# A change to a kernel

A Trainium2 kernel in raw Bass. Each change is traced through the code before it is run; then its result is given, and at the end why.

## The inputs

From the reference program:

~~~python
D_MODEL = 1024
BATCH = 1
SEQ = 128
DEPTH = 2
DEC_BATCH = 1
DEC_SEQ = 512
PAST_LEN = 128
GRID_W = 64
N_BRANCH = 4
BRANCH_W = 256
CONV_W = 3
GQA_HEADS = 4
GQA_KV_HEADS = 2
GQA_GROUP = GQA_HEADS // GQA_KV_HEADS
GQA_HEAD_DIM = 64
RET_HEADS = 4
RET_KEY_DIM = 64
RET_VAL_DIM = 64
RET_CHUNK = 128
DIFF_HEADS = 4
DIFF_HEAD_DIM = 32
Q_BLOCK = 128
ROPE_THETA = 10000.0
EPS = 1e-6
GQA_Q_W = GQA_HEADS * GQA_HEAD_DIM
GQA_KV_W = GQA_KV_HEADS * GQA_HEAD_DIM
RET_QK_W = RET_HEADS * RET_KEY_DIM
RET_V_W = RET_HEADS * RET_VAL_DIM
DIFF_QK_W = DIFF_HEADS * 2 * DIFF_HEAD_DIM
DIFF_V_W = DIFF_HEADS * 2 * DIFF_HEAD_DIM
IN_WIDTHS = (
    BRANCH_W, BRANCH_W, BRANCH_W, BRANCH_W,
    GQA_Q_W, GQA_KV_W, GQA_KV_W, BRANCH_W,
    RET_QK_W, RET_QK_W, RET_V_W, BRANCH_W,
    DIFF_QK_W, DIFF_QK_W, DIFF_V_W, BRANCH_W,
)
IN_W = sum(IN_WIDTHS)
kernel_name = "hybrid_prefix_diffusion_step"
~~~

The reference program's inputs, by name, type and shape:

~~~text
x_prompt: float32 [1, 128, 1024]
x_sample: float32 [1, 512, 1024]
cache_gqa_k: float32 [1, 2, 128, 2, 64]
cache_gqa_v: float32 [1, 2, 128, 2, 64]
cache_diff_k: float32 [1, 2, 128, 4, 2, 32]
cache_diff_v: float32 [1, 2, 128, 4, 64]
state_ret: float32 [1, 2, 2, 4, 64, 64]
c: float32 [1, 1024]
c_ctx: float32 [1024]
w_ada: float32 [2, 1024, 3072]
b_ada: float32 [2, 3072]
norm_gain: float32 [2, 1024]
w_in: float32 [2, 1024, 3840]
conv_w: float32 [2, 3, 256]
gqa_q_gain: float32 [2, 64]
gqa_k_gain: float32 [2, 64]
ret_decay: float32 [2, 2, 4]
diff_lambda: float32 [2, 4, 32]
diff_norm_gain: float32 [2, 64]
w_branch: float32 [2, 4, 256, 1024]
w_mgate: float32 [2, 1024, 4096]
w_out: float32 [2, 1024, 1024]
final_gain: float32 [1024]
~~~

## The kernel

This version passes the check below. Parts that the changes do not touch are left out, as marked.

~~~python
import math
from contextlib import ExitStack
import concourse.bass as bass
import concourse.mybir as mybir
from concourse.alu_op_type import AluOpType as ALU
ACT = mybir.ActivationFunctionType
AX = mybir.AxisListType
F32 = mybir.dt.float32
F32R = mybir.dt.float32r
P = 128
DM = 1024
KT = DM // P
DEPTH = 2
NT = 5
TOK = NT * P
HALF = TOK // 2
GRID_W = 64
CW = 256
WK = KT + 2
EPS = 1e-6
KEYS = 5 * P
CTX_KEYS = 5
O_SCALE = 2.0 ** -30
LAMBDA_INIT = [0.8 - 0.6 * math.exp(-0.3 * l) for l in range(DEPTH)]
A_BG, A_CG, A_IN, A_GATE = 0, 256, 512, 768
B_Q, B_KV, B_GATE = 1024, 1280, 1536
C_Q, C_K, C_V, C_GATE = 1792, 2048, 2304, 2560
D_Q, D_K, D_V, D_GATE = 2816, 3072, 3328, 3584
R_GAIN, R_BADA, R_CONV, R_CTX, R_C, R_END = 0, 16, 64, 76, 84, 92
C_ID, C_ONE, C_RF, C_GF, C_RB, C_GB, C_POS, C_HALF, C_END = 0, 128, 256, 384, 512, 640, 768, 772, 780
# ... lines 31 to 37 stand in the diff
def spread(main, side):
    out, at = [], 0
    for i, m in enumerate(main):
        out += m
        upto = (i + 1) * len(side) // len(main)
        for s in side[at:upto]:
            out += s
        at = upto
    return out
# ... lines 47 to 49 left out
    for g, _, steps in sorted(rows, key=lambda r: (r[0], r[1])):
        out[g] += steps
    return out
# ... lines 53 to 59 stand in the diff
    parts = 2 if br == "D" else 1
    for t in range(NT):
        for h in range(4):
            if br == "D" and h % 2 == 0:
                rows.append((g, 6, [Step("cat", l=l, br=br, what="q", t=t, part=h // 2)]))
                rows.append((g + 1, 0, [Step("turn", l=l, br=br, what="q", t=t, part=h // 2)]))
            if br == "B" and h == 0:
                rows.append((g, 6, [Step("cat", l=l, br=br, what="q", t=t, part=0)]))
                rows.append((g + 1, 0, [Step("turn", l=l, br=br, what="q", t=t, part=0)]))
            if br == "D" and t > 0:
                rows.append((g + 2, 9, [Step("map", l=l, br=br, t=t, h=h, comps=[0])]))
                rows.append((g + 3, 9, [Step("map", l=l, br=br, t=t, h=h, comps=[1])]))
                e = g + 3
                g += 2
            else:
                rows.append((g + 2, 9, [Step("map", l=l, br=br, t=t, h=h, comps=list(range(parts)))]))
                e = g + 2
                g += 1
            if br == "D":
                rows.append((e + 1, 8, [Step("comb", l=l, br=br, t=t, h=h)]))
                rows.append((e + 2, 1, [Step("pt", l=l, br=br, t=t, h=h)]))
                rows.append((e + 3, 2, [Step("pv", l=l, br=br, t=t, h=h)]))
                e += 3
            else:
                rows.append((e + 1, 1, [Step("pt", l=l, br=br, t=t, h=h)]))
                rows.append((e + 2, 2, [Step("pv", l=l, br=br, t=t, h=h)]))
                e += 2
            if h == 3:
                rows.append((e + 1, 7, [Step("onorm", l=l, br=br, t=t)]))
                rows.append((e + 2, 3, [Step("yturn", l=l, br=br, t=t)]))
    return staged(rows)
def retention_groups(l):
    rows = []
    for t in range(NT):
        rows.append((t, 5, [Step("kdecay", l=l, t=t)]))
        rows.append((t + 1, 0, [Step("delta", l=l, t=t)]))
    rows.append((NT + 1, 0, [Step("scan", l=l)]))
    g = NT
    for t in range(NT):
        rows.append((g, 6, [Step("qdecay", l=l, t=t)]))
        rows.append((g + 1, 3, [Step("rturn", l=l, t=t)]))
        rows.append((g + 2, 2, [Step("rscore", l=l, t=t)]))
        rows.append((g + 3, 1, [Step("rout", l=l, t=t)]))
        rows.append((g + 3, 7, [Step("onorm", l=l, br="C", t=t)]))
        rows.append((g + 4, 0, [Step("yturn", l=l, br="C", t=t)]))
        g += 2
    return staged(rows)
def make_plan():
    plan = []
    ada_left = {l: [Step("ada", l=l, c=c) for c in range(12)] for l in range(DEPTH)}
    n_chunk = [0]
    def chunk(l, src, col, branch=None):
        c = Step("split", l=l, n=n_chunk[0], src=src, col=col, branch=branch)
        n_chunk[0] += 1
# ... lines 114 to 120 stand in the diff
        phases = []
        def tok(src, col, dest):
            c = chunk(l, src, col)
            return c, [[Step("ztok", l=l, n=c.n, t=t, dest=dest)] for t in range(NT)]
# ... lines 125 to 133 left out
        p2 = [feat(D_GATE, "gate"), feat(A_CG, "cg"), feat(A_IN, "in"), feat(A_GATE, "agate"), feat(A_BG, "bg")]
        p3 = [gates(0, 0, q) for q in range(4)]
        p4 = [tok("w_in", B_KV, "bkv"), tok("w_in", B_Q, "bq"), feat(B_GATE, "gate")]
        p5 = [gates(3, 1, q) for q in range(4)]
        p6 = [tok("w_in", C_K, "ck"), tok("w_in", C_Q, "cq"), tok("w_in", C_V, "cv"), feat(C_GATE, "gate")]
        p7 = [gates(1, 2, q) for q in range(4)]
        p8 = [gates(2, 3, q) for q in range(4)]
        p9 = []
        for q in range(4):
# ... lines 143 to 180 stand in the diff
        u = units(p8)
# ... lines 182 to 215 stand in the diff
    pieces_of, es_turn, head_to, qslot_sc, last_big = {}, {}, {}, {}, {}
    raw_free = []
    for s in plan:
        k = s.kind
        s.before = dict(n)
# ... lines 221 to 268 left out
        if k in ("turn", "pt", "hturn", "rturn"):
            s.tp = n["tp"]
            s.tp_act = n["tp"]
            s.tp_h = n["hturn"]
# ... lines 273 to 279 stand in the diff
            s.sc = n["sc"]
            s.sc_exp, s.sc_sm = n["exps"], n["rscore"]
            n["sc"] += 1
# ... lines 283 to 325 left out
        if k in ("hstat", "onorm", "xout", "vec"):
            if k == "hstat" or (k == "onorm" and s.br != "B") or (k == "xout" and s.l == DEPTH - 1) or (k == "vec" and s.br == "B"):
                n["pow"] += 1
# ... lines 329 to 341 stand in the diff
            o_last[s.t % 2] = s.to + 1
# ... lines 343 to 350 stand in the diff
def build(nc, t_in, t_out, x_mid):
    plan = make_plan()
    ctx = ExitStack()
    with ctx:
        def sb(name, shape, dt=F32):
            return ctx.enter_context(nc.sbuf_tensor(name, shape, dt))
        def bank(name, cols=512):
            return ctx.enter_context(nc.psum_tensor(name, [P, cols], F32))
        def sem(name):
            return ctx.enter_context(nc.semaphore(name))
        h_hi = sb("h_hi", [P, KT, TOK], F32R)
        h_lo = sb("h_lo", [P, KT, TOK], F32R)
        w_raw = sb("w_raw", [P, 2, WK, CW])
        w_hi = sb("w_hi", [P, 2, WK, CW], F32R)
        w_lo = sb("w_lo", [P, 2, WK, CW], F32R)
        merged = sb("merged", [P, KT, TOK])
# ... lines 367 to 370 left out
        work = sb("work", [P, 4 * TOK + 2 * TOK + 1024])
        y_hi = sb("y_hi", [P, 2, TOK], F32R)
        y_lo = sb("y_lo", [P, 2, TOK], F32R)
        gy = sb("gy", [P, 2, TOK])
# ... lines 375 to 380 stand in the diff
        mask = sb("mask", [P, DEPTH, 4, P])
        rope_b = sb("rope_b", [P, 4, 2, 64])
        rope_d = sb("rope_d", [P, 4, 2, 32])
        cols = sb("cols", [P, R_END])
        cond = sb("cond", [P, KT, 2])
        mod = sb("mod", [P, DEPTH, 24, 2])
# ... lines 387 to 391 left out
        dq = sb("dq", [P, DEPTH, 4, 2])
        dk = sb("dk", [P, DEPTH, 4, 2])
# ... lines 394 to 396 left out
        rs = sb("rs", [P, 8])
        ssum = sb("ssum", [P, 8])
# ... lines 399 to 403 left out
        ident, ones = cst[:, 0:P], cst[:, P:2 * P]
        E, PT, CAT = 0, 4 * TOK, 6 * TOK
        catb = work[:, CAT:CAT + 1024]
        x_res = [za[:, 0:2, :].rearrange("p a b -> p (a b)"), za[:, 2:4, :].rearrange("p a b -> p (a b)"),
                 zv[:, 0:4, :].rearrange("p a b -> p (a b)"), work[:, E:E + 1024],
                 work[:, E + 1024:E + 2048]]
# ... lines 410 to 418 stand in the diff
        kdec = work[:, PT:PT + 512].rearrange("p (h a n) -> p h a n", h=4, a=2)
        smask = work[:, PT + 512:PT + 1024].rearrange("p (h n) -> p h n", h=4)
        G = [bank("G0"), bank("G1")]
        BK = bank("BK")
        S = bank("S", 1024)
# ... lines 424 to 430 stand in the diff
        bk_done, bk_evac, tg_used = sem("bk_done"), sem("bk_evac"), sem("tg_used")
        tp_done, tp_evac, h_half = sem("tp_done"), sem("tp_evac"), sem("h_half")
        to_done, to_evac = sem("to_done"), sem("to_evac")
        sc_done, max_ready, exp_done, sm_done, comb_done = sem("sc_done"), sem("max_ready"), sem("exp_done"), sem("sm_done"), sem("comb_done")
        cat_hi, cat_lo, src_ready = sem("cat_hi"), sem("cat_lo"), sem("src_ready")
        pow_ask, pow_done = sem("pow_ask"), sem("pow_done")
        sq_done, xn_done = sem("sq_done"), sem("xn_done")
        hh_done, hl_done = sem("hh_done"), sem("hl_done")
        y_ready, yh_done, yl_done = sem("y_ready"), sem("yh_done"), sem("yl_done")
        mh_done, ml_done = sem("mh_done"), sem("ml_done")
# ... lines 441 to 447 stand in the diff
        counts = plan[-1].total
        x_tile = lambda l, t: (x_mid[t * P:(t + 1) * P, :] if l else
# ... lines 450 to 456 stand in the diff
                vec_index[(s.l, s.br, s.t)] = len(vec_index) + 1
        on_index, yt_index = {}, {}
        for s in plan:
            if s.kind == "onorm" and s.br != "B":
# ... lines 461 to 483 left out
        def _(pool):
# ... lines 485 to 493 left out
            pool.dma_start(za[R_C:R_END, 0, 0:P], t_in["c"].rearrange("b (r c) -> (b r) c", c=P)).then_inc(params_in, 16)
            pool.dma_start(qk_gain[:, :, 0, :], t_in["gqa_q_gain"].partition_broadcast(P)).then_inc(params_in, 16)
            pool.dma_start(qk_gain[:, :, 1, :], t_in["gqa_k_gain"].partition_broadcast(P)).then_inc(params_in, 16)
            pool.dma_start(d_gain[:, :, :], t_in["diff_norm_gain"].partition_broadcast(P)).then_inc(params_in, 16)
            pool.dma_start(rb[:, 0:256], t_in["diff_lambda"].rearrange("l a d -> (l a d)").partition_broadcast(P)).then_inc(params_in, 16)
            pool.dma_start(lg[:, :, :, :].rearrange("p l a h -> p (l a h)"),
# ... lines 500 to 513 stand in the diff
                        pool.dma_start(kc[:, :], t_in["cache_diff_k"][0, s.l].rearrange("t h c d -> t (h c d)")).then_inc(cache_in, 16)
                        pool.dma_start(zv[:, NT, :], t_in["cache_diff_v"][0, s.l].rearrange("t h d -> t (h d)")).then_inc(cache_in, 16)
                if s.kind == "ztok" and s.t == 0:
                    if s.dest in ("dk", "dv"):
# ... lines 518 to 545 left out
                if s.kind == "delta" and s.t == 0:
                    pool.wait_ge(to_evac, s.to + 1)
                    for d in range(2):
                        pool.dma_start(t_out["state"][0, s.l, d].rearrange("h k v -> k h v"), ctx_state[64 * d:64 * d + 64, :, :]).then_inc(cache_out, 16)
                if s.kind == "xload":
                    pool.wait_ge(to_evac, s.before["to"])
# ... lines 552 to 557 stand in the diff
                    pool.wait_ge(mh_done, KT * (s.l + 1))
                    pool.dma_start(final_gain, t_in["final_gain"].partition_broadcast(P)).then_inc(gain_in, 16)
                if s.kind == "xout":
                    if s.l == DEPTH - 1:
                        pool.wait_ge(pow_ask, s.pow)
                        pool.tensor_tensor(rs[:, s.t:s.t + 1], st[:, s.t:s.t + 1], neg_half[:, 0:1], ALU.pow).then_inc(pow_done, 1)
                    if s.l < DEPTH - 1:
# ... lines 565 to 572 stand in the diff
                c = catb.rearrange("p (m a b d) -> p m a b d", m=8, a=2, b=2)
                if what == "k":
                    x = src.rearrange("p (m d) -> p m d", m=8).unsqueeze(2).broadcast_to([P, 8, 2, 32])
# ... lines 576 to 589 left out
        def cat_tile(s):
            return s.t if s.what == "q" else 0 if s.kt == CTX_KEYS else s.kt
        def e_slot(i):
            return work[:, E + (i % 4) * TOK:E + (i % 4 + 1) * TOK]
        def p_slot(i):
# ... lines 595 to 605 stand in the diff
            steps = [0]
            def after(ins):
                steps[0] += 1
                ins.then_inc(act_step, 1)
                act.wait_ge(act_step, steps[0])
# ... lines 611 to 617 left out
            pos = za[:, 2, 0:4]
# ... lines 619 to 633 left out
            for s in plan:
                k = s.kind
                if k == "split":
                    act.wait_ge(raw_in[s.slot], s.raw_target)
                    if s.n >= 2:
                        act.wait_ge(big_done, s.used_big)
                        if s.used_bk:
                            act.wait_ge(bk_done, s.used_bk)
# ... lines 642 to 659 stand in the diff
                        ins = nc.scalar.activation(hf[s.t % 2][:, kt * P:(kt + 1) * P], TP[:, kt * P:(kt + 1) * P], ACT.Identity,
                                                   scale=gs[:, kt, c:c + 1], bias=mod[:, s.l, kt, c:c + 1])
                    ins.then_inc(tp_evac, 1)
                    act.wait_ge(tp_evac, s.tp + 1)
                    act.wait_ge(h_half, done + 1)
                    if s.big0:
                        act.wait_ge(big_done, s.big0)
                    nc.scalar.activation(h_hi[:, :, s.t * P:(s.t + 1) * P], hf[s.t % 2].rearrange("p (k n) -> p k n", k=KT),
                                         ACT.Copy).then_inc(hh_done, 1)
# ... lines 669 to 682 stand in the diff
                        act.wait_ge(yl_done, s.before["ysplit"])
                    if k == "gate" or s.dest in ("gate", "agate"):
                        if s.tg >= 2:
                            act.wait_ge(tg_used, s.tg - 1)
                    act.wait_ge(big_done, s.big + 1)
# ... lines 688 to 697 left out
                    elif k == "zfeat":
                        half = slice(s.half * HALF, (s.half + 1) * HALF)
# ... lines 700 to 710 left out
                    elif (s.br, cat_tile(s)) == ("D", 0):
# ... lines 712 to 717 left out
                elif k == "turn":
                    act.wait_ge(tp_done, s.tp + 1)
                    if s.what == "k":
                        act.wait_ge(sc_done, s.before["sc"])
                        m = 8 if s.br == "D" else 4
                        nc.scalar.activation(k_stack[:, 0:m, s.kt * P:(s.kt + 1) * P], TP[:, 0:m * P].rearrange("p (m n) -> p m n", m=m),
                                             ACT.Copy).then_inc(tp_evac, 1)
                    else:
                        act.wait_ge(sc_done, s.q_free)
                        nc.scalar.activation(q_stack[:, s.qs % 2, :, :], TP[:, 0:512].rearrange("p (m n) -> p m n", m=4),
                                             ACT.Copy).then_inc(tp_evac, 1)
                elif k == "map":
                    act.wait_ge(max_ready, s.map + 1)
                    for i, c in enumerate(s.comps):
                        if s.e_free[i]:
                            act.wait_ge(tp_done, s.e_free[i])
                        col = (s.es + i) % 8
                        if s.t == 0:
                            src, dst = S[:, 512 * i:512 * i + P], e_slot(s.es + i)[:, 0:P]
                        else:
                            src = S[:, :].rearrange("p (a n) -> p a n", a=2)[:, :, 0:HALF]
                            dst = e_slot(s.es + i).rearrange("p (a n) -> p a n", a=2)
                        nc.scalar.activation(dst, src, ACT.Exp, bias=neg_max[:, col:col + 1],
                                             accum_out=e_sum[:, col:col + 1]).then_inc(exp_done, 1)
# ... lines 742 to 751 left out
                elif k == "ysplit":
                    if s.br == "A":
                        act.wait_ge(y_ready, 2 * (s.l + 1))
                    else:
                        act.wait_ge(to_evac, s.before["to"])
                    act.wait_ge(bk_done, s.before["bk"])
                    nc.scalar.activation(y_hi[:, :, :], y_source(s.br), ACT.Copy).then_inc(yh_done, 1)
                elif k == "msplit":
                    act.wait_ge(tg_used, s.before["tg"])
# ... lines 761 to 770 stand in the diff
            def after(*ins):
                for i in ins:
                    i.then_inc(dve_step, 1)
                steps[0] += len(ins)
                dve.wait_ge(dve_step, steps[0])
# ... lines 776 to 814 left out
            for s in plan:
                k = s.kind
                if k == "split":
                    for i, (a, b) in enumerate(s.parts):
                        dve.wait_ge(hi_done, s.piece + i + 1)
                        V.tensor_tensor(w_lo[:, s.n % 2, a:b, :], w_raw[:, s.slot, a:b, :], w_hi[:, s.n % 2, a:b, :].bitcast(F32),
# ... lines 821 to 832 stand in the diff
                    dve.wait_ge(pow_done, s.pow - 1)
                    dve.wait_ge(sq_done, s.l * NT + s.t + 1)
# ... lines 835 to 848 stand in the diff
                                              mod[:, s.l, kt, c:c + 1], ALU.mult, ALU.add)
                    ins.then_inc(h_half, 1)
                    dve.wait_ge(hh_done, done + 1)
                    V.tensor_tensor(h_lo[:, :, s.t * P:(s.t + 1) * P], hf[s.t % 2].rearrange("p (k n) -> p k n", k=KT),
                                    h_hi[:, :, s.t * P:(s.t + 1) * P].bitcast(F32), ALU.subtract).then_inc(hl_done, 1)
                elif k == "zfeat" and s.dest in ("gate", "agate"):
                    half = slice(s.half * HALF, (s.half + 1) * HALF)
# ... lines 856 to 859 left out
                elif k == "branch":
                    half = slice(s.half * HALF, (s.half + 1) * HALF)
# ... lines 862 to 869 left out
                    else:
                        V.scalar_tensor_tensor(out=t_, in0=t_, scalar=1.0, in1=BK[:, 0:HALF], op0=ALU.add,
                                               op1=ALU.mult).then_inc(bk_evac, 1)
                        dve.wait_ge(bk_evac, s.before["bkd"] + 1)
                        dve.wait_ge(tg_used, s.tg)
                        V.tensor_tensor(merged[:, s.j, half], merged[:, s.j, half], t_, ALU.add).then_inc(tg_used, 1)
                elif k == "conv":
                    dve.wait_ge(big_evac, s.before["big_act"])
# ... lines 878 to 890 stand in the diff
                elif k == "ysplit":
                    dve.wait_ge(yh_done, s.before["ysplit"] + 1)
# ... lines 893 to 952 left out
                elif k == "onorm" and s.br != "B":
# ... lines 954 to 962 left out
                    ins = V.tensor_tensor(o, o, rs[:, 0:4].unsqueeze(2).broadcast_to([P, 4, 64]), ALU.mult)
                    if s.br == "D":
                        after(ins)
                        ins = V.tensor_tensor(o, o, d_gain[:, s.l:s.l + 1, :].broadcast_to([P, 4, 64]), ALU.mult)
# ... lines 967 to 977 left out
                elif k == "delta":
                    dve.wait_ge(tp_done, s.before["tp"])
                    dve.wait_ge(to_done, s.to + 1)
                    src = TO[:, 0:256].rearrange("p (h n) -> p h n", h=4)
# ... lines 982 to 989 left out
                elif k == "scan":
                    dve.wait_ge(state_in, 32 * (s.l + 1))
                    dve.wait_ge(to_evac, s.before["to"])
                    for i in range(3):
                        for a, at, to in ((0, i, i + 1), (64, 3 - i, 2 - i)):
                            tmp = ra[a:a + 64, 0:256].rearrange("p (h n) -> p h n", h=4)
                            after(V.tensor_tensor(tmp, states[a:a + 64, at, :, :], cd[a:a + 64, s.l, :].unsqueeze(2).broadcast_to([64, 4, 64]), ALU.mult))
                            ins = V.tensor_tensor(states[a:a + 64, to, :, :], states[a:a + 64, to, :, :], tmp, ALU.add)
# ... lines 998 to 1012 left out
                elif k == "rout":
                    dve.wait_ge(to_done, s.to + 1)
# ... lines 1015 to 1021 stand in the diff
                    ins.then_inc(diag_done, 1)
                elif k == "gturn":
                    dve.wait_ge(tp_done, s.before["tp"])
                    dve.wait_ge(to_done, s.to + 1)
                    V.tensor_copy(gate_bc[:, s.k // 2, 512 * (s.k % 2):512 * (s.k % 2 + 1)], TO[:, 0:512]).then_inc(to_evac, 1)
# ... lines 1027 to 1029 left out
                elif k == "out":
# ... lines 1031 to 1035 left out
                    half = slice(s.q * CW, (s.q + 1) * CW)
# ... lines 1037 to 1049 left out
        def _(pe):
            mm = nc.tensor.matmul
# ... lines 1052 to 1056 left out
            pe.wait_ge(consts_in, 80)
            pe.wait_ge(params_in, 160)
            nc.tensor.transpose(TP[:, 0:R_END], za[0:R_END, 0, 0:P], ident[0:R_END, 0:R_END]).then_inc(setup_pe, 1)
# ... lines 1060 to 1079 stand in the diff
                        order = [(h_hi, w_hi), (h_lo, w_hi), (h_hi, w_lo)]
                    else:
# ... lines 1082 to 1097 stand in the diff
                    if s.bk_tg:
                        pe.wait_ge(tg_used, s.bk_tg)
                    pe.wait_ge(yl_done, s.before["ysplit"])
                    half = slice(s.half * HALF, (s.half + 1) * HALF)
# ... lines 1102 to 1106 left out
                    ins.then_inc(bk_done, 1)
                if k == "ada":
                    if s.bk_evac:
                        pe.wait_ge(bk_evac, s.bk_evac)
# ... lines 1111 to 1126 stand in the diff
                    pe.wait_ge(cat_lo, s.cat)
                    for i in range(8 if (s.what, s.br) == ("k", "D") else 4):
                        ins = nc.tensor.transpose(TP[:, i * P:(i + 1) * P], catb[:, i * P:(i + 1) * P], ident)
                    ins.then_inc(tp_done, 1)
                elif k == "map":
# ... lines 1132 to 1136 left out
                    for i, comp in enumerate(s.comps):
                        if s.t == 0:
                            outs = [(S[:, 512 * i:512 * i + P], slice(CTX_KEYS * P, (CTX_KEYS + 1) * P))]
                        else:
                            outs = [(S[:, 0:HALF], slice(0, HALF)), (S[:, 512:512 + HALF], slice(HALF, TOK))]
# ... lines 1142 to 1180 left out
                elif k == "rturn":
                    tp_free(s)
                    pe.wait_ge(qdec_done, NT * s.l + s.t + 1)
                    for i in range(8):
                        src = catb[:, i * P:(i + 1) * P] if i < 4 else za[:, s.t, (i - 4) * P:(i - 3) * P]
# ... lines 1186 to 1239 left out
def kernel(**inputs):
# ... lines 1241 to 1248 left out
    x_mid = nc.dram_tensor("x_mid", (NT * P, DM), F32, kind="Internal").ap()
# ... lines 1250 to 1252 left out
~~~

## The check

Each version is built for the chip and then run in the instruction-level simulator with its race detector on. The run must end, and the outputs must be finite and agree with the reference within bounds. A version can fail by a data race, a semaphore race, a deadlock, NaN or inf, wrong values, a read of memory that it has not written, or a refusal by the build. The simulator fills memory that was never written with NaN and refuses most reads of bytes that still belong to an earlier tile.

## Change 1, to the kernel above

~~~diff
--- before.py
+++ after.py
@@ -31,7 +31,8 @@
 ROPE_B, ROPE_D = 4 * 2 * 64, 4 * 2 * 32
 class Step:
     def __init__(self, kind, l=0, br="", t=0, h=0, n=0, kt=0, what="", part=0, comps=(), src="", col=0, branch=None,
-                 c=0, blk=0, half=0, j=0, pi=0, dest="", b=0, k=0, q=0):
+                 c=0, blk=0, half=0, j=0, pi=0, dest="", b=0, k=0, q=0, of=None):
+        self.of = of
         self.kind, self.l, self.br, self.t, self.h, self.n, self.kt = kind, l, br, t, h, n, kt
         self.what, self.part, self.comps, self.src, self.col, self.branch = what, part, comps, src, col, branch
         self.c, self.blk, self.half, self.j, self.pi, self.dest, self.b, self.k, self.q = c, blk, half, j, pi, dest, b, k, q
@@ -53,7 +54,7 @@
 def attention_groups(l, br):
     rows = []
     g = 0
-    for i, kt in enumerate([CTX_KEYS, 0, 1, 2, 3, 4]):
+    for i, kt in enumerate([0, CTX_KEYS, 1, 2, 3, 4]):
         rows.append((g + i, 5, [Step("cat", l=l, br=br, what="k", kt=kt)]))
         rows.append((g + i + 1, 0, [Step("turn", l=l, br=br, what="k", kt=kt)]))
     g = 7
@@ -114,7 +115,8 @@
         return c
     for l in range(DEPTH):
         if l == 0:
-            plan += ada_left[0][:8]
+            for s in ada_left[0][:8]:
+                plan += [s, Step("adat", l=0, c=s.c)]
             later = ada_left[0][8:] + ada_left[1]
         else:
             later = ada_left[1][12:]
@@ -143,38 +145,43 @@
             c = chunk(l, "w_out", q * CW)
             p9.append((c, [[Step("out", l=l, n=c.n, t=t, q=q)] for t in range(NT)]))
         def units(ch):
-            return [[("chunk", c)] * (k == 0) + u for c, us in ch for k, u in enumerate(us)]
+            out = []
+            for c, us in ch:
+                for k, u in enumerate(us):
+                    out += [[("chunk", c)] * (k == 0) + [Step("pass", l=l, n=c.n, q=0, of=u[0])], [Step("pass", l=l, n=c.n, q=1, of=u[0])], u]
+            return out
         body = []
         u = units(p1)
-        body += [Step("hstat", l=l, t=0), Step("hstat", l=l, t=1), Step("hturn", l=l, t=0)]
+        flat = lambda groups: [s for g in groups for s in g]
+        if l == 0:
+            body += [Step("hstat", l=l, t=t) for t in range(3)] + [Step("hturn", l=l, t=0), Step("hstat", l=l, t=3)]
+            for t in range(NT):
+                if t + 1 < NT:
+                    body += [Step("hturn", l=l, t=t + 1)]
+                if t == 0:
+                    body += [Step("hstat", l=l, t=4)]
+                body += flat(u[3 * t:3 * t + 3])
+        else:
+            body += [Step("hturn", l=l, t=3)] + flat(u[0:3]) + [Step("hturn", l=l, t=4)] + flat(u[3:15])
         for t in range(NT):
-            if t + 1 < NT:
-                body += [Step("hturn", l=l, t=t + 1)]
-                if t + 2 < NT:
-                    body += [Step("hstat", l=l, t=t + 2)]
-            body += u[t]
-        body += u[5]
-        for t in range(4):
-            body += u[6 + t] + [Step("vec", l=l, br="D", t=t)]
-        body += [Step("vec", l=l, br="D", t=4)]
+            body += flat(u[15 + 3 * t:18 + 3 * t]) + [Step("vec", l=l, br="D", t=t)]
         dg = attention_groups(l, "D")
-        m = u[10:] + units(p2) + units(p3)
-        pos = 5 + 16
-        m[pos] = m[pos] + [Step("conv", l=l, b=0)]
-        m[pos + 1] = m[pos + 1] + [Step("conv", l=l, b=1)]
-        m[pos + 3] = m[pos + 3] + [Step("convend", l=l, b=0), Step("convend", l=l, b=1), Step("ysplit", l=l, br="A")]
+        m = u[30:] + units(p2) + units(p3)
+        pos = 3 * (5 + 16)
+        for i in range(8):
+            m[pos + 1 + i] = m[pos + 1 + i] + [Step("conv", l=l, b=i // 4, part=i % 4)]
+        m[pos + 11] = m[pos + 11] + [Step("convend", l=l, b=0), Step("convend", l=l, b=1), Step("ysplit", l=l, br="A")]
         body += spread(m, dg)
         u = units(p4)
         u[0] = u[0] + [Step("ysplit", l=l, br="D")]
-        body += sum(u[:5], [])
-        for t in range(4):
-            body += u[5 + t] + [Step("vec", l=l, br="B", t=t)]
-        body += u[9] + [Step("vec", l=l, br="B", t=4)]
-        body += spread(u[10:] + units(p5), attention_groups(l, "B"))
+        body += flat(u[:15])
+        for t in range(NT):
+            body += flat(u[15 + 3 * t:18 + 3 * t]) + [Step("vec", l=l, br="B", t=t)]
+        body += spread(u[30:] + units(p5), attention_groups(l, "B"))
         u = units(p6)
         u[0] = u[0] + [Step("ysplit", l=l, br="B")]
-        body += sum(u[:15], [])
-        body += spread(u[15:] + units(p7), retention_groups(l))
+        body += flat(u[:45])
+        body += spread(u[45:] + units(p7), retention_groups(l))
         side = [[Step("ysplit", l=l, br="C"), Step("xload", l=l)]]
         for k in range(4):
             side += [[Step("gdiag", l=l, k=k)], [Step("gturn", l=l, k=k)]]
@@ -182,34 +189,41 @@
         body += side[0] + spread(u, side[1:])
         for kt in range(KT):
             body += [Step("msplit", l=l, kt=kt)]
-        body += sum(units(p9), [])
+        u = units(p9)
+        body += flat(u[:45])
         for t in range(NT):
-            body += [Step("xout", l=l, t=t)]
+            body += flat(u[45 + 3 * t:48 + 3 * t])
+            body += [Step("xout", l=l, t=t)] + ([Step("hstat", l=l + 1, t=t)] if l + 1 < DEPTH else [])
+            if l + 1 < DEPTH and t >= 2:
+                body += [Step("hturn", l=l + 1, t=t - 2)]
         chunks = [e[1] for e in body if isinstance(e, tuple)]
         nxt = {c.n: d for c, d in zip(chunks, chunks[1:])}
         out, lead, seen, since = [], [chunks[0]], 0, 0
-        big = ("ztok", "zfeat", "gate", "out")
-        current = None
+        current = due = None
         for e in body:
             if isinstance(e, tuple):
                 current = e[1]
                 continue
             out.append(e)
-            if e.kind in big and current is not None:
+            if e.kind == "pass" and current is not None:
                 if current.n in nxt:
                     out.append(nxt[current.n])
                 current = None
+            if e.kind == "pass" and due:
+                out.append(due)
+                due = None
             if e.kind == "zfeat" or e.kind == "branch":
                 since += 1
                 if since >= 4 and later:
                     out.append(later.pop(0))
+                    due = Step("adat", l=out[-1].l, c=out[-1].c)
                     since = 0
         assert not later
         plan += lead + out
     return number(plan)
 def number(plan):
     n = dict.fromkeys(("big", "big_act", "out", "bk", "merge2", "tg", "tp", "hturn", "to", "sc", "maps", "exps", "rscore",
-                       "pieces", "raw", "pow", "es", "head", "comb", "cat", "hstat", "ysplit", "msplit", "mod",
+                       "adat", "pieces", "raw", "pow", "es", "head", "comb", "cat", "hstat", "ysplit", "msplit", "mod",
                        "qturn", "kdecay", "qdecay", "rt", "ada", "adaev", "used", "gturn", "vec", "store", "bkd"), 0)
     raw_total = [0, 0]
     chunk_big, chunk_bk = {}, {}
@@ -273,7 +287,7 @@
             n["tp"] += 1
         if k == "hturn":
             n["hturn"] += 1
-        if k in ("pv", "yturn", "delta", "rout", "gturn"):
+        if k in ("pv", "yturn", "delta", "rout", "gturn", "adat"):
             s.to = n["to"]
             n["to"] += 1
         if k in ("map", "rscore"):
@@ -329,13 +343,13 @@
                 s.pow = n["pow"]
             if k in ("hstat", "vec"):
                 n[k] += 1
-        if k == "ysplit":
-            n["ysplit"] += 1
+        if k in ("ysplit", "adat"):
+            n[k] += 1
         if k in ("msplit", "kdecay", "qdecay"):
             n[k] += 1
     o_last = {}
-    layer_big = {}
-    pows = {}
+    outs = {(s.l, s.t): s.big + 1 for s in plan if s.kind == "out"}
+    pows, turned = {}, {}
     for s in plan:
         s.total = n
         if s.kind == "yturn":
@@ -343,8 +357,10 @@
         if s.kind in ("pv", "rout"):
             s.o_free = o_last.get(s.t % 2, 0)
         if s.kind == "hturn":
-            s.big0 = layer_big.setdefault(s.l, s.before["big"])
+            s.big0 = outs.get((s.l - 1, s.t), 0)
             s.pow = pows[(s.l, s.t)]
+            s.tp_slot = turned.get((s.l, s.t - 2), turned.get((s.l - 1, s.t + 2), 0))
+            turned[(s.l, s.t)] = s.tp + 1
         if s.kind == "hstat":
             pows[(s.l, s.t)] = s.pow
     return plan
@@ -375,6 +391,7 @@
         tg = sb("tg", [P, 2, HALF])
         ra = sb("ra", [P, 512])
         rb = sb("rb", [P, 512])
+        ada_rows = sb("ada_rows", [2, CW])
         o_s = sb("o_s", [P, 2, 256])
         cst = sb("cst", [P, 256])
         neg_half = sb("neg_half", [P, 8])
@@ -410,9 +427,10 @@
         gate_bc = work[:, PT:PT + 2048].rearrange("p (c n) -> p c n", c=2)
         gdiag = ra[:, :].rearrange("p (k n) -> p k n", k=4)
         final_gain = merged[:, 0:2, :].rearrange("p a b -> p (a b)")[:, 0:DM]
-        xs = [work[:, E:E + 1024], work[:, E + 1024:E + 2048]]
-        hf = [merged[:, 0:2, :].rearrange("p a b -> p (a b)")[:, 0:DM],
-              merged[:, 2:4, :].rearrange("p a b -> p (a b)")[:, 0:DM]]
+        mflat = merged[:, :, :].rearrange("p a b -> p (a b)")
+        xn = [mflat[:, 0:DM], mflat[:, DM:2 * DM]]
+        hf = [mflat[:, 2 * DM:3 * DM], mflat[:, 3 * DM:4 * DM]]
+        squares = mflat[:, 4 * DM:5 * DM]
         rt = work[:, E:E + 1024].rearrange("p (k n) -> p k n", k=8)
         states = work[:, E + 1024:E + 2048].rearrange("p (c h n) -> p c h n", c=4, h=4)
         ctx_state = work[:, E + 2048:E + 2304].rearrange("p (h n) -> p h n", h=4)
@@ -424,7 +442,7 @@
         TP = bank("TP", 1024)
         TO = bank("TO")
         raw_in = [sem("raw_in0"), sem("raw_in1")]
-        params_in, consts_in, cache_in, x_in, xr_in = sem("params_in"), sem("consts_in"), sem("cache_in"), [sem("x_in0"), sem("x_in1")], sem("xr_in")
+        params_in, consts_in, cache_in, x_in, xr_in = sem("params_in"), sem("consts_in"), sem("cache_in"), [sem(f"x_in{t}") for t in range(NT)], sem("xr_in")
         state_in, gain_in = sem("state_in"), sem("gain_in")
         hi_done, lo_done = sem("hi_done"), sem("lo_done")
         big_done, big_evac, out_evac = sem("big_done"), sem("big_evac"), sem("out_evac")
@@ -441,7 +459,7 @@
         onorm_done = sem("onorm_done")
         kdec_done, qdec_done, scan_done = sem("kdec_done"), sem("qdec_done"), sem("scan_done")
         diag_done, gbc_done = sem("diag_done"), sem("gbc_done")
-        x_added, x_new, stored, cache_out = sem("x_added"), sem("x_new"), sem("stored"), sem("cache_out")
+        x_added, x_new, stored, cache_out = sem("x_added"), sem("x_new"), [sem(f"stored{t}") for t in range(NT)], sem("cache_out")
         dve_step, act_step, pool_step = sem("dve_step"), sem("act_step"), sem("pool_step")
         setup_act, setup_dve, setup_pe, mod_done = sem("setup_act"), sem("setup_dve"), sem("setup_pe"), sem("mod_done")
         vec_done = sem("vec_done")
@@ -450,7 +468,6 @@
                                t_in["x_prompt"][0] if t == 0 else t_in["x_sample"][0, (t - 1) * P:t * P, :])
         y_tile = lambda t: t_out["y_prompt"][0] if t == 0 else t_out["y_sample"][0, (t - 1) * P:t * P, :]
         x_mid_tile = lambda t: x_mid[t * P:(t + 1) * P, :]
-        hturn_tp = {(s.l, s.t): s.tp + 1 for s in plan if s.kind == "hturn"}
         vec_index = {}
         for s in plan:
             if s.kind == "vec" and (s.br, s.t) != ("D", 0):
@@ -500,14 +517,10 @@
                            t_in["ret_decay"].rearrange("l a h -> (l a h)").partition_broadcast(P)).then_inc(params_in, 16)
             for s in plan:
                 if s.kind == "hstat":
-                    if s.t >= 2:
-                        pool.wait_ge(tp_done, hturn_tp[(s.l, s.t - 2)])
-                    if s.l > 0:
-                        pool.wait_ge(stored, 16 * NT * s.l)
                     if (s.l, s.t) == (0, 0):
                         pool.wait_ge(setup_dve, 11)
-                    src = x_tile(s.l, s.t)
-                    pool.dma_start(xs[s.t % 2], src).then_inc(x_in[s.t % 2], 16)
+                        for t in range(NT):
+                            pool.dma_start(x_res[t], x_tile(0, t)).then_inc(x_in[t], 16)
                     if s.t == 0:
                         if s.l > 0:
                             pool.wait_ge(to_done, s.before["to"])
@@ -552,6 +565,8 @@
                     pool.wait_ge(tp_evac, s.before["tp"])
                     pool.wait_ge(cache_out, 16 * 6 * (s.l + 1))
                     for t in range(NT):
+                        if s.l > 0:
+                            pool.wait_ge(stored[t], 16 * s.l)
                         pool.dma_start(x_res[t], x_tile(s.l, t)).then_inc(xr_in, 16)
                 if s.kind == "msplit" and s.kt == KT - 1 and s.l == DEPTH - 1:
                     pool.wait_ge(ml_done, KT * (s.l + 1))
@@ -565,8 +580,9 @@
                         pool.wait_ge(x_added, 4 * NT * s.l + 3 * NT + s.t + 1)
                     else:
                         pool.wait_ge(x_new, s.t + 1)
-                    pool.dma_start(x_mid_tile(s.t) if s.l < DEPTH - 1 else y_tile(s.t), x_res[s.t]).then_inc(stored, 16)
-            pool.wait_ge(stored, 16 * NT * DEPTH)
+                    pool.dma_start(x_mid_tile(s.t) if s.l < DEPTH - 1 else y_tile(s.t), x_res[s.t]).then_inc(stored[s.t], 16)
+            for t in range(NT):
+                pool.wait_ge(stored[t], 16 * DEPTH)
             pool.wait_ge(cache_out, 16 * 6 * DEPTH)
         def kv_view(br, what, src):
             if br == "D":
@@ -595,11 +611,6 @@
             return work[:, PT + (i % 2) * TOK:PT + (i % 2 + 1) * TOK]
         def y_source(br):
             return merged[:, 2:4, :] if br == "A" else gy[:, :, :]
-        x_count = {}
-        for s in plan:
-            if s.kind == "hstat":
-                x_count[(s.l, s.t)] = 16 * (1 + sum(1 for k in x_count if k[1] % 2 == s.t % 2))
-        layer = {l: next(s for s in plan if s.kind == "hstat" and s.l == l) for l in range(DEPTH)}
         A_SLOT = {"bg": 0, "cg": 2, "in": 4, "agate": 6}
         @block.scalar
         def _(act):
@@ -642,18 +653,21 @@
                     for a, b in s.parts:
                         nc.scalar.activation(w_hi[:, s.n % 2, a:b, :], w_raw[:, s.slot, a:b, :], ACT.Copy).then_inc(hi_done, 1)
                 elif k == "hstat":
-                    act.wait_ge(x_in[s.t % 2], x_count[(s.l, s.t)])
-                    if s.t == 0:
-                        act.wait_ge(tp_done, s.before["tp"])
-                        act.wait_ge(setup_dve, 11)
-                    nc.scalar.activation(catb, xs[s.t % 2], ACT.Square, accum_out=ssum[:, s.t:s.t + 1]).then_inc(sq_done, 1)
+                    if s.l == 0:
+                        act.wait_ge(x_in[s.t], 16)
+                    else:
+                        act.wait_ge(x_added, 4 * NT * s.l - NT + s.t + 1)
+                        act.wait_ge(ml_done, KT * s.l)
+                    if s.before["hstat"]:
+                        act.wait_ge(sq_done, s.before["hstat"])
+                    nc.scalar.activation(squares, x_res[s.t], ACT.Square, accum_out=ssum[:, s.t:s.t + 1]).then_inc(sq_done, 1)
                 elif k == "hturn":
                     act.wait_ge(mod_done, s.l + 1)
                     act.wait_ge(tp_done, s.tp + 1)
                     done = s.l * NT + s.t
-                    if s.t >= 2:
+                    if done >= 2:
                         act.wait_ge(hl_done, done - 1)
-                    elif s.l > 0:
+                    if s.l > 0:
                         act.wait_ge(ml_done, KT * s.l)
                     c = 0 if s.t == 0 else 1
                     for kt in range(4):
@@ -669,14 +683,16 @@
                 elif k in ("ztok", "zfeat", "gate"):
                     g = G[s.bank]
                     if k == "ztok" and s.t == 0:
-                        if s.l > 0 and s.dest in ("dk", "dv"):
-                            act.wait_ge(stored, 16 * NT * s.l)
-                        if s.dest == "dk":
-                            act.wait_ge(setup_dve, 11)
                         if s.dest in ("bkv", "ck"):
                             act.wait_ge(to_done, s.before["to"])
                             act.wait_ge(cat_lo, s.before["cat"])
                             act.wait_ge(cache_out, 16 * (6 * s.l + (2 if s.dest == "bkv" else 4)))
+                    if k == "ztok" and s.dest in ("dk", "dq", "dv"):
+                        x_there = [2] if s.dest == "dv" else [min(s.t // 2, 1)]
+                        for t in x_there:
+                            act.wait_ge(xn_done, NT * s.l + t + 1)
+                            if s.l > 0:
+                                act.wait_ge(stored[t], 16 * s.l)
                     if k == "zfeat" and s.dest == "cg":
                         act.wait_ge(hl_done, NT * (s.l + 1))
                     if k == "zfeat" and s.dest == "gate":
@@ -761,10 +777,10 @@
                     act.wait_ge(big_done, s.before["big"])
                     nc.scalar.activation(h_hi[:, s.kt, :], merged[:, s.kt, :], ACT.Copy).then_inc(mh_done, 1)
                 elif k == "xout" and s.l == DEPTH - 1:
-                    act.wait_ge(out_evac, s.before["out"])
-                    act.wait_ge(x_added, 4 * NT * (s.l + 1))
+                    act.wait_ge(x_added, 4 * NT * (s.l + 1) - NT + s.t + 1)
                     act.wait_ge(sq_done, DEPTH * NT + s.t)
-                    nc.scalar.activation(hf[1], x_res[s.t], ACT.Square, accum_out=ssum[:, s.t:s.t + 1]).then_inc(sq_done, 1)
+                    act.wait_ge(ml_done, KT * DEPTH)
+                    nc.scalar.activation(squares, x_res[s.t], ACT.Square, accum_out=ssum[:, s.t:s.t + 1]).then_inc(sq_done, 1)
         @block.vector
         def _(dve):
             steps = [0]
@@ -821,12 +837,18 @@
                                         ALU.subtract).then_inc(lo_done, 1)
                 elif k == "ada":
                     dve.wait_ge(bk_done, s.bk + 1)
+                    dve.wait_ge(to_done, s.before["to"])
+                    V.tensor_copy(ada_rows[0:2, :], BK[0:2, 0:CW]).then_inc(bk_evac, 1)
+                elif k == "adat":
+                    dve.wait_ge(to_done, s.to + 1)
                     b0 = R_BADA + 24 * s.l + 2 * s.c
-                    V.tensor_tensor(mod[:, s.l, 2 * s.c:2 * s.c + 2, :], BK[:, 0:4].rearrange("p (b c) -> p b c", b=2),
-                                    cols[:, b0:b0 + 2].unsqueeze(2).broadcast_to([P, 2, 2]), ALU.add).then_inc(bk_evac, 1)
+                    V.tensor_tensor(mod[:, s.l, 2 * s.c:2 * s.c + 2, :], TO[:, 0:4].rearrange("p (b c) -> p b c", b=2),
+                                    cols[:, b0:b0 + 2].unsqueeze(2).broadcast_to([P, 2, 2]), ALU.add).then_inc(to_evac, 1)
                 elif k == "hstat":
                     if s.t == 0:
-                        dve.wait_ge(bk_evac, s.before["bkd"])
+                        dve.wait_ge(to_evac, s.before["to"])
+                        if s.l > 0:
+                            dve.wait_ge(hh_done, NT * s.l)
                         V.scalar_tensor_tensor(out=gs[:, :, :], in0=mod[:, s.l, KT:2 * KT, :], scalar=1.0,
                                                in1=cols[:, R_GAIN + KT * s.l:R_GAIN + KT * (s.l + 1)].unsqueeze(2).broadcast_to([P, KT, 2]),
                                                op0=ALU.add, op1=ALU.mult).then_inc(mod_done, 1)
@@ -835,14 +857,18 @@
                     V.tensor_scalar(st[:, s.t:s.t + 1], ssum[:, s.t:s.t + 1], 1.0 / DM, EPS, ALU.mult, ALU.add).then_inc(pow_ask, 1)
                 elif k == "hturn":
                     dve.wait_ge(pow_done, s.pow)
-                    V.tensor_scalar(xs[s.t % 2], xs[s.t % 2], rs[:, s.t:s.t + 1], None, ALU.mult).then_inc(xn_done, 1)
+                    if s.tp_slot:
+                        dve.wait_ge(tp_done, s.tp_slot)
+                    if s.l > 0:
+                        dve.wait_ge(ml_done, KT * s.l)
+                        dve.wait_ge(mh_done, KT * s.l)
+                    V.tensor_scalar(xn[s.t % 2], x_res[s.t], rs[:, s.t:s.t + 1], None, ALU.mult).then_inc(xn_done, 1)
                     dve.wait_ge(tp_done, s.tp + 1)
                     dve.wait_ge(mod_done, s.l + 1)
                     done = s.l * NT + s.t
-                    if s.t >= 2:
+                    if done >= 2:
                         dve.wait_ge(hh_done, done - 1)
-                    elif s.l > 0:
-                        dve.wait_ge(mh_done, KT * s.l)
+                        dve.wait_ge(hl_done, done - 1)
                     c = 0 if s.t == 0 else 1
                     for kt in range(4, KT):
                         ins = V.tensor_scalar(hf[s.t % 2][:, kt * P:(kt + 1) * P], TP[:, kt * P:(kt + 1) * P], gs[:, kt, c:c + 1],
@@ -878,13 +904,17 @@
                     dve.wait_ge(tg_used, s.before["tg"])
                     g, y = merged[:, 4 + s.b, :], merged[:, 2 + s.b, :]
                     w = [cols[:, R_CONV + 6 * s.l + 2 * i + s.b:R_CONV + 6 * s.l + 2 * i + s.b + 1] for i in range(3)]
-                    after(V.tensor_tensor(g, y, g, ALU.mult))
-                    after(V.tensor_scalar(y, g, w[1], None, ALU.mult))
-                    after(*[V.scalar_tensor_tensor(out=y[:, a + 1:b], in0=g[:, a:b - 1], scalar=w[0], in1=y[:, a + 1:b],
+                    if s.part == 0:
+                        after(V.tensor_tensor(g, y, g, ALU.mult))
+                        after(V.tensor_scalar(y, g, w[1], None, ALU.mult))
+                    if s.part == 1:
+                        after(*[V.scalar_tensor_tensor(out=y[:, a + 1:b], in0=g[:, a:b - 1], scalar=w[0], in1=y[:, a + 1:b],
+                                                       op0=ALU.mult, op1=ALU.add) for a, b in ((0, P), (P, TOK))])
+                    if s.part == 2:
+                        after(*[V.scalar_tensor_tensor(out=y[:, a:b - 1], in0=g[:, a + 1:b], scalar=w[2], in1=y[:, a:b - 1],
                                                    op0=ALU.mult, op1=ALU.add) for a, b in ((0, P), (P, TOK))])
-                    after(*[V.scalar_tensor_tensor(out=y[:, a:b - 1], in0=g[:, a + 1:b], scalar=w[2], in1=y[:, a:b - 1],
-                                                   op0=ALU.mult, op1=ALU.add) for a, b in ((0, P), (P, TOK))])
-                    after(V.tensor_tensor(y, y, merged[:, 6 + s.b, :], ALU.mult))
+                    if s.part == 3:
+                        after(V.tensor_tensor(y, y, merged[:, 6 + s.b, :], ALU.mult))
                 elif k == "convend":
                     dve.wait_ge(big_evac, s.before["big_act"])
                     V.tensor_tensor(merged[:, 2 + s.b, :], merged[:, 2 + s.b, :], merged[:, s.b, :], ALU.mult).then_inc(y_ready, 1)
@@ -1015,7 +1045,7 @@
                     V.tensor_copy(o_s[:, s.t % 2, :], TO[:, 0:256]).then_inc(to_evac, 1)
                 elif k == "gdiag":
                     dve.wait_ge(to_done, s.before["to"])
-                    dve.wait_ge(bk_evac, s.before["bkd"])
+                    dve.wait_ge(to_evac, s.before["to"])
                     for i in range(4):
                         kt = 4 * (s.k % 2) + i
                         ins = V.tensor_scalar(gdiag[:, i, :], ident, mod[:, s.l, 2 * KT + kt, s.k // 2:s.k // 2 + 1], None, ALU.mult)
@@ -1060,20 +1090,26 @@
             pe.wait_ge(setup_dve, 3)
             for s in plan:
                 k = s.kind
-                if k in ("ztok", "zfeat", "gate", "out"):
-                    if s.bank_free and s.bank_free[0] == "act":
+                if k in ("pass", "ztok", "zfeat", "gate", "out"):
+                    i = s.q if k == "pass" else 2
+                    if k == "pass":
+                        s = s.of
+                        k = "main"
+                    if i > 0:
+                        pass
+                    elif s.bank_free and s.bank_free[0] == "act":
                         pe.wait_ge(big_evac, s.bank_free[1])
                     elif s.bank_free:
                         pe.wait_ge(out_evac, s.bank_free[1])
-                    if k == "ztok" and s.dest == "dk":
+                    if s.kind == "ztok" and s.dest == "dk":
                         pe.wait_ge(hl_done, NT * s.l + s.t + 1)
-                    elif k == "out":
+                    elif s.kind == "out":
                         pe.wait_ge(ml_done, KT * (s.l + 1))
                     else:
                         pe.wait_ge(hl_done, NT * (s.l + 1))
                     w = s.n % 2
                     pe.wait_ge(hi_done, s.pieces)
-                    token = k in ("ztok", "out")
+                    token = s.kind in ("ztok", "out")
                     g = G[s.bank]
                     if token:
                         t = slice(s.t * P, (s.t + 1) * P)
@@ -1082,16 +1118,17 @@
                         half = slice(s.half * HALF, (s.half + 1) * HALF)
                         c = slice(s.blk * P, (s.blk + 1) * P)
                         order = [(w_hi, h_hi), (w_hi, h_lo), (w_lo, h_hi)]
-                    for i, (a, b) in enumerate(order):
-                        if i == 2:
-                            pe.wait_ge(lo_done, s.pieces)
-                        for kt in range(KT):
-                            first, last = i == 0 and kt == 0, i == 2 and kt == KT - 1
-                            if token:
-                                ins = mm(g[:, 0:CW], a[:, kt, t], b[:, w, kt, :], start=first, stop=last)
-                            else:
-                                ins = mm(g[:, 0:HALF], a[:, w, kt, c], b[:, kt, half], start=first, stop=last)
-                    ins.then_inc(big_done, 1)
+                    a, b = order[i]
+                    if i == 2:
+                        pe.wait_ge(lo_done, s.pieces)
+                    for kt in range(KT):
+                        first, last = i == 0 and kt == 0, i == 2 and kt == KT - 1
+                        if token:
+                            ins = mm(g[:, 0:CW], a[:, kt, t], b[:, w, kt, :], start=first, stop=last)
+                        else:
+                            ins = mm(g[:, 0:HALF], a[:, w, kt, c], b[:, kt, half], start=first, stop=last)
+                    if i == 2:
+                        ins.then_inc(big_done, 1)
                 if k == "branch":
                     if s.bk_evac:
                         pe.wait_ge(bk_evac, s.bk_evac)
@@ -1111,16 +1148,21 @@
                     if s.bk_tg:
                         pe.wait_ge(tg_used, s.bk_tg)
                     pe.wait_ge(raw_in[s.slot], s.raw_target)
+                    for kt in range(KT):
+                        ins = mm(BK[0:2, 0:CW], cond[:, kt, :], w_raw[:, s.slot, kt, :], start=kt == 0, stop=kt == KT - 1)
+                    ins.then_inc(bk_done, 1)
+                elif k == "adat":
+                    if s.to:
+                        pe.wait_ge(to_evac, s.to)
+                    pe.wait_ge(bk_evac, s.before["bkd"])
                     for b in range(2):
-                        for kt in range(KT):
-                            ins = mm(BK[:, 2 * b:2 * b + 2], w_raw[:, s.slot, kt, b * P:(b + 1) * P], cond[:, kt, :],
-                                     start=kt == 0, stop=kt == KT - 1)
-                    ins.then_inc(bk_done, 1)
+                        ins = nc.tensor.transpose(TO[:, 2 * b:2 * b + 2], ada_rows[0:2, b * P:(b + 1) * P], ident[0:2, 0:2])
+                    ins.then_inc(to_done, 1)
                 elif k == "hturn":
                     tp_free(s)
                     pe.wait_ge(xn_done, s.l * NT + s.t + 1)
                     for kt in range(KT):
-                        ins = nc.tensor.transpose(TP[:, kt * P:(kt + 1) * P], xs[s.t % 2][:, kt * P:(kt + 1) * P], ident)
+                        ins = nc.tensor.transpose(TP[:, kt * P:(kt + 1) * P], xn[s.t % 2][:, kt * P:(kt + 1) * P], ident)
                     ins.then_inc(tp_done, 1)
                 elif k == "turn":
                     tp_free(s)
~~~

### Trace

1. The hunks, in order.
 - `Step` gains `of`. `attention_groups` swaps the first two key tiles.
 - The plan gains `adat`, which uses PSUM `TO`, and `pass` (q=0,1), so each G-bank group is issued in three pieces. `units` triples its list.
 - `hstat`/`hturn` of layer 1 move into layer 0's tail. `conv` splits into four parts.
 - `number` counts `adat`; `big0` becomes per token; `tp_slot` is new.
 - `ada_rows` [2,256] is new. `xs` goes; `xn`, `hf`, `squares` lie in `merged`.
 - `x_in` has five semaphores and `stored` five. The waits on `stored` move.
 - ACT, DVE and PE bodies follow suit.

2. Three passes. The PE takes `i = s.q if k == "pass" else 2`. For unit 0: pass 0 runs kt 0..7 with start at kt=0, pass 1 follows, and the unit itself ends with stop and `big_done`. The bank waits sit under `i > 0: pass`, so only pass 0 takes them. `spread` can put attention work between passes, but that writes S, TP or TO. PSUM accumulation bits belong to a bank, so the open G group is undisturbed. The printed weight waits `hi_done, s.pieces` and `lo_done` remain.

3. Conv positions. Units left in m: five dv, then gate 5..8, cg 9..12, in 13..16, agate 17..20, bg 21..24. Element 63 is bg unit 0's first pass. The parts sit at m[64]..m[71] and `convend` at m[74], which is the fourth bg unit. Part 0 needs cg, in and agate, all earlier. `convend` needs all bg, and its own `big_evac` wait covers them. Indices agree.

4. `ada`/`adat`. The matmul writes `BK[0:2, 0:CW]`; DVE copies it to `ada_rows` after `to_done, s.before["to"]`, so the previous transposes have read the rows. PE waits `bk_evac, s.before["bkd"]` and `to_evac, s.to`, transposes two rows into `TO[:, 0:2]` and `TO[:, 2:4]`, and DVE adds the bias. Shapes: [2,128] in, [128,2] out, identity 2x2. Do `gs` readers see every `mod` value? DVE waits `to_evac, s.before["to"]` at hstat t=0. That closes it.

5. `merged` regions: 8*640 = 5120 columns. `xn` takes 0..2047, `hf` 2048..4095, `squares` 4096..5119: exact. In layer 1 they overwrite the msplit source. ACT hstat waits `ml_done, KT * s.l`, DVE hturn waits `ml_done` and `mh_done`, ACT hturn waits `ml_done`. Feature evacuation into slot 2 waits `hl_done, NT*(l+1)`, and later slots follow it on ACT. `hf[0]` at layer 1, t=0: done=5, `hl_done >= 4` misses the fifth, yet `ml_done >= 8` lies far behind it. Closed.

6. `h_hi` rewritten during the out projection. `outs[(0,t)]` keeps the last q, so hturn(1,t) waits for q=3 of token t. With hturn(1,0) placed after xout t=2, that unit has been issued. No cycle appears: hturn(1,0) needs hstat(1,0), which needs `x_added >= 16` (20-5+0+1), reached by out q=3, t=0.

7. First loads: Pool waits `setup_dve, 11` and fills all five `x_res`, tiles 0 and 1 in `za`, 2 in `zv`, 3 and 4 in `work` at E. Each has its own `x_in[t]`, so no count is shared. ACT hstat waits 16 on its own one. DVE reads `x_res[t]` for `xn` only after `pow_done`, which lies behind that Square.

8. Who overwrites `x_res` afterwards? Token evacuation of dk/dq into `za` slot t waits `xn_done` for tile min(t//2,1): t=0,1 for tile 0, t=2,3 for tile 1. dv waits tile 2, which is `zv[:, 0:4]`. The reads by DVE of tiles 3 and 4 are finished before any D score, since later units need `hl_done` for all five tokens.

9. In layer 1 the same tiles have one more reader: `pool.dma_start(x_mid_tile(s.t) ..., x_res[s.t]).then_inc(stored[s.t], 16)` at xout of layer 0. Before the change ACT waited `stored, 16 * NT * s.l` (80) at the first dk tile, covering all five stores. The replacement waits `stored[t]` only for t in `x_there`: 0, 1 and 2. Who waits on `stored[3]` and `stored[4]` before `work` is written again?

10. The writer is ACT at `map`: `e_slot(i)` is `work[:, E + (i%4)*640 ...]`, so slots cover E+0..E+2559. `x_res[3]` is E+0..1023 and `x_res[4]` is E+1024..2047. For layer 1's D branch the first map (t=0) writes 128 columns at the start of slots, and t>0 maps fill whole slots. Its waits are `max_ready` and `tp_done, s.e_free[i]`. Neither includes a store's completion.

11. Can the order come indirectly? The semaphore `stored` is now a list, so an unchanged hidden `wait_ge(stored, ...)` could not stand; the uses are those in the diff: ACT dk/dq/dv, Pool at `xload`, and the end of the kernel. The `xload` wait in layer 1 comes after the attention branches. `max_ready` descends from matmuls, and those from `hl_done` and `xn_done`, which order DVE's and ACT's reads of tiles 3 and 4 but not the DMA's read. Pool's further instructions follow the issue of the store, not its completion. The Trainium skill's DMA page says completion is not FIFO for an issuing engine and that only the full increment shows the transfer finished, so `stored[2]` says nothing of tiles 3 and 4. The layer 1 cache load issued at hstat t=0 even precedes those stores.

12. Hence two DMA reads of `work` (xout of layer 0, t=3 and t=4) and ACT's Exp writes in layer 1 have no ordering edge. In time the store is probably long complete, so values would come out right; a detector that goes by ordering still reports it.

13. Remaining places. `ssum`: in layer 1 column t is rewritten after `x_added`. `tp_slot` for layer 1 t=0 names hturn (0,2), but `ml_done` covers the rest. Pool's last waits, 32 for each `stored[t]`, match two stores each.

14. Weighing: the passes, adat, conv and buffer moves close on printed lines. The store of tiles 3 and 4 against the exponent slots does not, on any schedule. No earlier deadlock or wrong value was found. The forecast is a data race on `work` between an output DMA and ACT in layer 1.

Verdict before the run: it fails with a data race (chance of passing: 8 in 100).

### Result

The version failed with a data race.

~~~text
RaceCondition: Single-core race (core 0)
WRITE(work) without proper synchronization with prior op READ(work) that updates stored3 to 16, but this WRITE only waited on stored3 >= 0. The prior op is SDMA packets on SWDGE queue 0 (qPoolDynamic) engines 0,1,2,3,4,5,6,7,8,9,10,11,12,13,14,15 (#42 on engine 0).
Prior Instruction I-377 :  PL DMACopy wait:S[x_added]>=19 out=[dt.float32@x_mid_set+393216:[[1024, 128], [1, 1024]]] in=[dt.float32@work_set:[[4864, 128], [1, 1024]]] queue=qPoolDynamic mode=Copy oob_is_err=True cce_op=AluOpType.bypass single_packet=False ant_dge_precooked=False  update:S[stored3]+=16
Current Instruction I-1875 : ACT Activation wait:S[tp_done]>=69 out=[dt.float32@work_set:[[4864, 128], [1, 128]], dt.float32@e_sum_set+4:[[8, 128], [1, 1]]] in=[dt.float32@S_set:[[1024, 128], [1, 128]], dt.float32@neg_max_set+4:[[8, 128], [1, 1]], 1, 0] func=ActivationFunctionType.Exp  update:S[exp_done]++1
~~~

## Trying a fix

Steps 9 to 12 found it: I-377 is layer 0's token 3 store, I-1875 layer 1's first Exp into `e_slot`, with `stored3` unawaited. ACT must wait for stores 3 and 4 before `map`; the `dv` evacuations precede it, so `x_there` gains both tiles.

~~~diff
--- before.py
+++ after.py
@@ -689,5 +689,5 @@
                             act.wait_ge(cache_out, 16 * (6 * s.l + (2 if s.dest == "bkv" else 4)))
                     if k == "ztok" and s.dest in ("dk", "dq", "dv"):
-                        x_there = [2] if s.dest == "dv" else [min(s.t // 2, 1)]
+                        x_there = [2, 3, 4] if s.dest == "dv" else [min(s.t // 2, 1)]
                         for t in x_there:
                             act.wait_ge(xn_done, NT * s.l + t + 1)
~~~

ACT now waits 16 on `stored[3]` and `stored[4]` at layer 1's first `dv` unit, third in `m`, well before the first `map` that `spread` places there. Both stores, and every `hturn` behind the added `xn_done` counts, stand earlier in the plan, so no cycle appears and no space is added. The run stopped early in layer 1, so a later race there, or one through left-out lines, may still be hidden. Chance of passing: 84 in 100.

The patched version passed the check.

The run confirms that order on stores 3 and 4 before layer 1's first `map` ends the race and closes no cycle; the patched version was not run on a chip. The patch cures the fault. It makes `dv` evacuation wait for two stores whose bytes it does not write, an overlap given up. The added `xn_done` counts order nothing new, since `dv` matmuls already wait `hl_done, NT * (s.l + 1)`. That `dv` leads `m` is step 3's reading, from left-out lines.

## Why change 1 failed

The rule comes from the message, and the Trainium skill's DMA page agrees: only a DMA's full completion count shows that all of its data has landed. An engine that overwrites the source of a store must therefore be ordered after that store; a wait on its own semaphore, direct or through another engine's wait, gives that order. Before the change, ACT's `act.wait_ge(stored, 16 * NT * s.l)` at the first dk or dv tile put its Exp writes behind all five stores, and Pool's wait for the same count at `hstat` did so for the loads into `xs`. The change took both away.

On a chip the order is equally absent, and a late store would send exponents to `x_mid`; many matmuls lie between, so whether damage would occur is unclear.

The trace in hindsight. Steps 9 to 11 decided it: waits for tiles 0, 1 and 2, against a writer over `E` to `E`+2559.

Step 1 is too wide in "`hstat`/`hturn` of layer 1 move into layer 0's tail": every `hstat` moves, but only `hturn` 0 to 2 do, and `hturn` 3 and 4 stay in layer 1's body.

Step 3 is false in "Part 0 needs cg, in and agate". Part 0 reads `merged[:, 2 + s.b, :]` and `merged[:, 4 + s.b, :]`, which are cg and in; agate, `merged[:, 6 + s.b, :]`, is read in part 3.

Step 11's conclusion holds, but the FIFO sentence it cites stands under HWDGE ordering, while the store ran on SWDGE `qPoolDynamic`. The conclusion does not need it: store 2 is issued before stores 3 and 4, so its completion cannot show that their later reads are done.

Step 11's inference that no unseen wait covers tile 3 is settled by the first run's message. Tile 4 was never reported: the patched version waits for both tiles, so no run shows tile 4 alone. Step 8 relied on left-out evacuation lines.

To carry over. When one wait on a shared store counter is split into per-tile semaphores, list each tile's buffer and find, for every later writer of those bytes, a wait on that tile's own semaphore or another chain of order that starts at that DMA, aliased scratch included.
